# A change to a kernel

A Trainium2 kernel in Tile. Each change is traced through the code before it is run; then its result is given, and at the end why.

## The inputs

From the reference program:

~~~python
D_MODEL = 1024
BATCH = 1
SEQ = 1024
DEPTH = 2
MIX_WIDTH = D_MODEL
MLA_WIDTH = D_MODEL // 2
SSM_WIDTH = MIX_WIDTH - MLA_WIDTH
V_HEAD = 64
N_HEADS = MLA_WIDTH // V_HEAD
QK_NOPE = 64
QK_ROPE = 32
Q_LORA = D_MODEL // 4
KV_LORA = D_MODEL // 8
ROPE_BASE = 10000.0
Q_BLOCK = 128
ATTN_SCALE = 1.0 / math.sqrt(QK_NOPE + QK_ROPE)
SSM_CH = 16
SSM_GROUPS = SSM_WIDTH // SSM_CH
SSM_STATE = 64
STEP_MIN = 0.001
STEP_MAX = 0.1
OFF_KV = Q_LORA
OFF_KR = OFF_KV + KV_LORA
OFF_SSM = OFF_KR + QK_ROPE
IN_WIDTH = OFF_SSM + SSM_WIDTH
N_EXPERT_GROUPS = 4
EXPERTS_PER_GROUP = 8
N_EXPERTS = N_EXPERT_GROUPS * EXPERTS_PER_GROUP
TOP_K = 2
D_EXPERT = D_MODEL // 4
DISPATCH_BLOCK = 128
PLE_DIM = 256
EPS = 1e-6
kernel_name = "hymba_mla_s5_hiermoe_ple"
~~~

The reference program's inputs, by name, type and shape:

~~~text
x: float32 [1, 1024, 1024]
p: float32 [2, 1, 1024, 256]
positions: int32 [1, 1024]
g_mix_norm: float32 [2, 1024]
w_in: float32 [2, 1024, 928]
g_q_lat: float32 [2, 256]
w_q_up: float32 [2, 256, 768]
g_kv_lat: float32 [2, 128]
w_kv_up: float32 [2, 128, 1024]
ssm_a_re: float32 [2, 32, 64]
ssm_a_im: float32 [2, 32, 64]
ssm_b_re: float32 [2, 32, 64, 16]
ssm_b_im: float32 [2, 32, 64, 16]
ssm_c_re: float32 [2, 32, 16, 64]
ssm_c_im: float32 [2, 32, 16, 64]
ssm_d: float32 [2, 32, 16]
ssm_log_step: float32 [2, 32]
w_glu: float32 [2, 512, 512]
b_glu: float32 [2, 512]
g_attn_out: float32 [2, 512]
g_ssm_out: float32 [2, 512]
w_out: float32 [2, 1024, 1024]
g_moe_norm: float32 [2, 1024]
w_group_router: float32 [2, 1024, 4]
b_group_router: float32 [2, 4]
w_expert_router: float32 [2, 1024, 32]
b_expert_router: float32 [2, 32]
w_exp_gate: float32 [2, 32, 1024, 256]
w_exp_up: float32 [2, 32, 1024, 256]
w_exp_down: float32 [2, 32, 256, 1024]
g_ple_norm: float32 [2, 1024]
w_ple_gate: float32 [2, 1024, 1024]
w_ple_proj: float32 [2, 256, 1024]
g_final: float32 [1024]
~~~

## The kernel

This version passes the check below. Parts that the changes do not touch are left out, as marked.

~~~python
import math
from contextlib import ExitStack
import numpy as np
import concourse.bass as bass
import concourse.tile as tile
from concourse import mybir
from concourse.bass import ds
from concourse.masks import make_identity
F32 = mybir.dt.float32
F32R = mybir.dt.float32r
BF = mybir.dt.bfloat16
I32 = mybir.dt.int32
AF = mybir.ActivationFunctionType
OP = mybir.AluOpType
AX = mybir.AxisListType
PSUM = bass.MemoryType.PSUM
DRAM = bass.MemoryType.DRAM
D = 1024
S = 1024
NL = 2
NT = 8
H = 8
EPS = 1e-6
INW = 928
NG, NCH, NST = 32, 16, 64
NE, DE = 32, 256
NX = 3
NA = 6
NR = (14, 15)
SB = 1
NOV = 16
NS, E0 = 5, 8
NCOL = NE + NX + NOV
PD = 256
SCALE = 1.0 / math.sqrt(96.0)
TWO_PI_HI = 6.28125
TWO_PI_MID = float(np.float32(np.float16(2 * math.pi - TWO_PI_HI)))
TWO_PI_LO = 2 * math.pi - TWO_PI_HI - TWO_PI_MID
MAGIC = 12582912.0
def body(ctx, tc, io, out, dbg=None):
    nc = tc.nc
    V, A, G, T = nc.vector, nc.scalar, nc.gpsimd, nc.tensor
    dma = nc.sync.dma_start
    stop = dbg.get("stop") if dbg else None
    def r(ap):
        return ap.bitcast(F32)
    def pool(name, bufs, side, **kw):
        return tc.alloc_tile_pool(name=name, bufs=bufs, side=side, reuse_waits="tile", **kw)
    def bcast_row(ap, n):
        return bass.AP(tensor=ap.tensor, offset=ap.offset, ap=[[0, 128], [1, n]])
    const = ctx.enter_context(tc.tile_pool(name="const", bufs=1, side="left"))
    dram = ctx.enter_context(tc.tile_pool(name="dram", bufs=1, space=DRAM))
    st = ctx.enter_context(tc.tile_pool(name="st", bufs=4, side="left"))
    junk = ctx.enter_context(tc.tile_pool(name="junk", bufs=1, side="left"))
    ps = ctx.enter_context(tc.tile_pool(name="ps", bufs=2, space=PSUM))
    def big():
        return ps.tile([128, 1024], F32, name="big", tag="big")
    def trp():
        return ps.tile([128, 512], F32, name="trp", tag="trp")
    def accp():
        return ps.tile([128, 512], F32, name="accp", tag="accp")
    def dump(name, ap):
        if dbg is not None and name in dbg:
            dma(dbg[name], ap)
    hmid = [dram.tile([S, D], F32, name=f"hmid{l}") for l in range(NL)]
    hnext = dram.tile([S, D], F32, name="hnext")
    y2 = [dram.tile([2 * S, D], F32, name=f"y2{l}") for l in range(NL)]
    ysd = dram.tile([S, 512], F32, name="ysd")
    ppd = dram.tile([S, D], F32, name="ppd")
    btd = [dram.tile([128, NG, 128], F32, name=f"btd{l}") for l in range(NL)]
    cmd = [dram.tile([128, NG, 128], F32, name=f"cmd{l}") for l in range(NL)]
    ttd = [dram.tile([128, NG, 128], F32, name=f"ttd{l}") for l in range(NL)]
    kd = [dram.tile([8, 128, 128], F32, name=f"kd{l}") for l in range(NL)]
    cosd = [dram.tile([128, NG // 2, 128], F32, name=f"cosd{l}") for l in range(NL)]
    sind = [dram.tile([2, 128, NG // 2, 128], F32, name=f"sind{l}") for l in range(NL)]
    tview = lambda d: d.rearrange("(p t) c -> p t c", t=NT)
    ident = const.tile([128, 128], F32)
    make_identity(nc, ident)
    identb = const.tile([128, 128], BF)
    V.tensor_copy(identb, ident)
    nhalf = const.tile([128, 8], F32)
    V.memset(nhalf, -0.5)
    maskb = const.tile([128, 128], BF)
    trib = const.tile([128, 128], BF)
    onesb = const.tile([128, 128], BF)
    V.memset(onesb, 1.0)
    iota128 = const.tile([128, 128], F32)
    pcol = const.tile([128, 1], F32)
    sg = const.tile([128, 1], F32)
    code = const.tile([128, 2, NT], F32)
    desc4 = const.tile([128, 4], F32)
    desc32 = const.tile([128, 32], F32)
    edyn = const.tile([128, NE], F32)
    epos = const.tile([128, NE], F32)
    thr7 = const.tile([128, 7], F32)
    iov = const.tile([128, NX + NOV], F32)
    mask16 = const.tile([128, 16], F32)
    fold = const.tile([128, 64], F32)
    qtab = const.tile([128, S], F32)
    ktab = const.tile([128, NT, 64], F32)
    def iota(t_, pattern, base, cm):
        G.iota(t_, pattern, base=base, channel_multiplier=cm, allow_small_or_imprecise_dtypes=True)
# ... lines 103 to 114 left out
    V.tensor_scalar(trib, iota128, pcol, None, op0=OP.is_gt)
# ... lines 116 to 119 left out
    def rsqrt(dst, src, scale, bias):
        n = src.shape[1]
        m = st.tile([128, n], F32, name="rsq_m")
        G.tensor_scalar(m, src, scale, bias, op0=OP.mult, op1=OP.add)
        G.tensor_tensor(dst, m, nhalf[:, :n], OP.pow)
    def rms_col(src, n, name, scale=None, dst=None):
        ss = st.tile([128, 1], F32, name=name + "ss")
        jk = junk.tile([128, n], BF, name="junk", tag="junk")
        A.activation(jk, src, AF.Square, accum_out=ss)
        rs = dst if dst is not None else st.tile([128, 1], F32, name=name + "rs")
        rsqrt(rs, ss, scale if scale else 1.0 / n, EPS)
        return rs
    def split(Hd, Ld, src):
        A.activation(Hd, src, AF.Copy)
        V.tensor_tensor(Ld, src, r(Hd), OP.subtract)
    def wsplit(Hd, Ld, raw, g):
        if g is None:
            A.activation(Hd, raw, AF.Copy)
            V.tensor_tensor(Ld, raw, r(Hd), OP.subtract)
        else:
            A.activation(Hd, raw, AF.Copy, scale=g)
            V.scalar_tensor_tensor(Ld, raw, g, r(Hd), op0=OP.mult, op1=OP.subtract)
    def load_raw(stage, src, n, bufs=2):
        raw = stage.tile([128, n], F32, name="wraw", bufs=bufs)
        dma(raw, src)
        return raw
    def load_split(w, raw, g):
        wsplit(w[:, 0], w[:, 1], raw, g)
        return w
    def load_wide(wpool, stage, src, n, gcol, name, k0=0, k1=None, tiles=None, bufs=2):
        tiles = [] if tiles is None else tiles
        for k in range(k0, k1 or src.shape[0] // 128):
            raw = load_raw(stage, src[128 * k:128 * k + 128], n, bufs)
            tiles.append(load_split(wpool.tile([128, 2, n], F32R, name=f"{name}{k}", bufs=1), raw, gcol(k)))
        return tiles
    def transpose_split(xt, src, nk):
        for k4 in range(0, nk, 4):
            n = min(4, nk - k4)
            tp = trp()
            for k in range(n):
                T.transpose(tp[:, 128 * k:128 * k + 128], src[:, 128 * (k4 + k):128 * (k4 + k) + 128], ident)
            fl = lambda x: x.rearrange("p k c -> p (k c)")
            split(fl(xt[:, 0, k4:k4 + n]), fl(xt[:, 1, k4:k4 + n]), tp[:, 0:128 * n])
    def mm3(dst, xt, w, nk, c0, c1):
        for k in range(nk):
            xh, xl = xt[:, 0, k], xt[:, 1, k]
            wh, wl = w[k][:, 0, c0:c1], w[k][:, 1, c0:c1]
            T.matmul(dst, xh, wh, start=(k == 0), stop=False)
            T.matmul(dst, xh, wl, start=False, stop=False)
            T.matmul(dst, xl, wh, start=False, stop=(k == nk - 1))
    def step(gen, n=1):
        for _ in range(n):
            try:
                next(gen)
            except StopIteration:
                return False
        return True
    def drain(gen):
        while True:
            try:
                next(gen)
            except StopIteration as e:
                return e.value
    def reduce_angle(p, ang, n, name="ang_k"):
        k = p.tile([128, n], F32, name=name)
        V.tensor_scalar(k, ang, 1.0 / (2 * math.pi), MAGIC, op0=OP.mult, op1=OP.add)
        V.tensor_scalar(k, k, -MAGIC, None, op0=OP.add)
        for c in (TWO_PI_HI, TWO_PI_MID, TWO_PI_LO):
            V.scalar_tensor_tensor(ang, k, -c, ang, op0=OP.mult, op1=OP.add)
        V.tensor_scalar(ang, ang, math.pi, -math.pi, op0=OP.min, op1=OP.max)
    def sincos(p, ang, n):
        s = p.tile([128, n], F32, name="sc_s")
        c = p.tile([128, n], F32, name="sc_c")
        A.activation(s, ang, AF.Sin)
        V.scalar_tensor_tensor(c, ang, -1.0, ang, op0=OP.mult, op1=OP.max)
        V.tensor_scalar(c, c, -1.0, math.pi / 2, op0=OP.mult, op1=OP.add)
        A.activation(c, c, AF.Sin)
        return s, c
    gcols = []
    def gains(l):
        raw = st.tile([35, 128], F32, name="graw", bufs=1)
        pos = 0
        for nm, n in (("g_mix_norm", 8), ("g_q_lat", 2), ("g_kv_lat", 1), ("g_attn_out", 4),
                      ("g_ssm_out", 4), ("g_moe_norm", 8), ("g_ple_norm", 8)):
            dma(raw[pos:pos + n], io[nm][l].rearrange("(k p) -> k p", p=128))
            pos += n
        tp = trp()
        T.transpose(tp[:, 0:35], raw, ident[0:35, 0:35])
        gc = const.tile([128, 35], F32, name=f"gc{l}")
        V.tensor_copy(gc, tp[:, 0:35])
        gcols.append(gc)
    decay = const.tile([128, NL * NG], F32, name="decay")
    def rope_gen(side):
        rp = pool("rope", 1, side)
        colc = rp.tile([128, 128], F32, name="colc")
        cold = rp.tile([128, 128], F32, name="cold")
# ... lines 216 to 225 left out
        fcol = rp.tile([128, 2], F32, name="fcol")
        V.tensor_copy(fcol, tp[:, 0:256:128])
        tab = rp.tile([128, S], F32, name="tab")
        for q in range(2):
            cs_ = slice(512 * q, 512 * q + 512)
            ang = rp.tile([128, 512], F32, name="ang")
            posi = rp.tile([128, 512], I32, name="posi")
# ... lines 233 to 249 left out
    def cmul(eng, p, dr, di, ar, ai, br, bi, shape, name, eng2=None, tags=None):
        e2 = eng2 or eng
        tg = tags or (name + "x", name + ("y" if eng2 else "x"))
        t = p.tile([128] + shape, F32, name=tg[0])
        eng.tensor_tensor(dr, ar, br, OP.mult)
        eng.tensor_tensor(t, ai, bi, OP.mult)
        eng.tensor_tensor(dr, dr, t, OP.subtract)
        t2 = p.tile([128] + shape, F32, name=tg[1])
        e2.tensor_tensor(di, ar, bi, OP.mult)
        e2.tensor_tensor(t2, ai, br, OP.mult)
        e2.tensor_tensor(di, di, t2, OP.add)
    def s5_setup(l, side):
        LG = NG
        HG = LG // 2
        adma = nc.scalar.dma_start
        sp = pool("s5a", 1, side)
        par = sp.tile([128, 8, LG], F32, name="par")
        pai = sp.tile([128, 8, LG], F32, name="pai")
        Fr = sp.tile([128, 8, LG], F32, name="Fr")
        Fi = sp.tile([128, 8, LG], F32, name="Fi")
        bs1 = sp.tile([128, LG, NCH], F32, name="bs1")
        bs2 = sp.tile([128, LG, NCH], F32, name="bs2")
        cs1 = sp.tile([128, LG, NCH], F32, name="cs1")
        cs2 = sp.tile([128, LG, NCH], F32, name="cs2")
        dv = sp.tile([128, LG // 4, NCH], F32, name="dv")
        zt = sp.tile([16, 112], F32, name="zt")
        wc = sp.tile([128, 14, HG], F32, name="wc")
        s1 = pool("s5p", 1, side)
        nv = iter(range(100))
        def sv():
            return s1.tile([128, LG], F32, name=f"sv{next(nv)}")
        raw = s1.tile([LG, 4, NST], F32, name="lraw")
# ... lines 282 to 286 left out
        craw = s1.tile([128, 4, 128], F32, name="craw")
        adma(craw[:, :, 0:64], io["ssm_c_re"][l].rearrange("(b g) h p -> (g h) b p", b=4))
        adma(craw[:, :, 64:128], io["ssm_c_im"][l].rearrange("(b g) h p -> (g h) b p", b=4))
        braw = s1.tile([LG, 2, NST * NCH], F32, name="braw")
# ... lines 291 to 320 left out
        A.activation(gh(cs1), tp, AF.Copy, scale=sg)
# ... lines 322 to 347 left out
        pdr = s1.tile([128, 8, LG], F32, name="pdr")
        pdi = s1.tile([128, 8, LG], F32, name="pdi")
# ... lines 350 to 362 left out
        pr, pi = cs, sn
# ... lines 364 to 376 left out
        elo = sb.tile([128, 2, HG, 16], F32, name="elo", bufs=1)
        ehi = sb.tile([128, 2, HG, 8], F32, name="ehi", bufs=1)
# ... lines 379 to 388 left out
        def table(gb):
# ... lines 390 to 392 left out
            bl = sb.tile([128, 4, 8, NCH], F32, name="bl")
            t1 = sb.tile([128, 4, 8, NCH], F32, name="blt")
# ... lines 395 to 397 left out
            cm = sb.tile([128, 4, 9, NCH], F32, name="cm9")
            t2 = sb.tile([128, 4, 8, NCH], F32, name="cmt")
# ... lines 400 to 407 left out
            bt = sb.tile([128, 4, 128], F32, name="btc")
# ... lines 409 to 416 left out
            ks = sb.tile([128, 128], F32, name="ks")
# ... lines 418 to 421 left out
        def rotation(q):
# ... lines 423 to 426 left out
            er = sb.tile(sh, F32, name="bl")
            ei = sb.tile(sh, F32, name="cmt")
            cmul(V, sb, er, ei, hb(0), hb(1), lb(0), lb(1), [4, 8, 16], "", eng2=G, tags=("blt", "cm9"))
            en = sb.tile(sh, F32, name="btc")
# ... lines 431 to 446 left out
    class P1:
        def __init__(self, l, hin):
            self.l, self.hin, self.x = l, hin, {}
        def a(self, t, pool_, bufs):
            ht = pool_.tile([128, D], F32, name="ht", bufs=bufs)
            dma(ht, self.hin[:, t, :])
            rs = rms_col(ht, D, "h")
            V.tensor_scalar(ht, ht, rs, None, op0=OP.mult)
            self.x[t] = ht
        def b(self, t, pool_):
            xt = pool_.tile([128, 2, 8, 128], F32R, name="xt", bufs=2)
            transpose_split(xt, self.x[t], 8)
            self.x[t] = xt
        def mm(self, t, w):
            pz = big()
            mm3(pz[:, 0:416], self.x[t], w, 8, 0, 416)
            mm3(pz[:, 512:1024], self.x[t], w, 8, 416, INW)
            self.x[t] = pz
        def c(self, t, p1, zu):
            pz = self.x[t]
            zl = p1.tile([128, 416], F32, name="zl")
            A.activation(zl, pz[:, 0:416], AF.Copy)
            V.tensor_copy(zu[:, :, t, :], pz[:, 512:1024].rearrange("p (g h) -> p g h", h=NCH))
            self.x[t] = zl
        def d(self, t, p1):
# ... lines 472 to 474 left out
            zs = p1.tile([128, 512], F32, name="zs")
            V.tensor_scalar(zs[:, 0:256], zl[:, 0:256], rq, None, op0=OP.mult)
            V.tensor_scalar(zs[:, 256:384], zl[:, 256:384], rk, None, op0=OP.mult)
            ka = p1.tile([128, 32], F32, name="ka")
            kb = p1.tile([128, 32], F32, name="kb")
# ... lines 480 to 485 left out
        def e(self, t, lat, kk0):
            zs = self.x.pop(t)
            tp = trp()
            for k in range(4):
                T.transpose(tp[:, 128 * k:128 * k + 128], zs[:, 128 * k:128 * k + 128], ident)
            split(lat[:, 0, :, t::8], lat[:, 1, :, t::8], tp[:, 0:384].rearrange("p (k c) -> p k c", c=128))
            split(kk0[64:128, 0, t::8], kk0[64:128, 1, t::8], tp[64:128, 384:512])
    def first_pools(side):
        kp = pool("kka", 1, side)
        return kp, kp.tile([128, 2, S], F32R, name="kk0"), pool("win", 1, side)
    nxt = None
    hsrc = io["x"][0]
    for l in range(NL):
        hrows_in = hsrc
        hin = tview(hsrc)
        X, Y = ("left", "right") if l % 2 == 0 else ("right", "left")
        zup = pool("zu", 1, X)
        zu = zup.tile([128, NG, NT, NCH], F32, name="zu")
        latp = pool("lat", 1, X)
        lat = latp.tile([128, 2, 3, S], F32R, name="lat")
# ... lines 506 to 541 left out
        wq = p2a.tile([128, 2, 2, 8, 128], F32R, name="wq")
        wk = p2a.tile([128, 2, 2, 512], F32R, name="wk")
# ... lines 544 to 548 left out
        for j in range(2):
            raw = p1.tile([128, 512], F32, name="wraw")
# ... lines 551 to 557 left out
        vt = p2.tile([128, NT, 512], F32, name="vt")
        oo = p2.tile([128, NT, 512], F32, name="oo")
        kk = [kk0] + [p2.tile([128, 2, S], F32R, name=f"kk{i}") for i in (1, 2)]
# ... lines 561 to 563 left out
        qh, rv, pts = {}, {}, {}
        def v_proj(i):
            pv = accp()
            cs_ = slice(128 * i, 128 * i + 128)
            T.matmul(pv, lat[:, 0, 2, cs_], wk[:, 0, 1], start=True, stop=False)
            T.matmul(pv, lat[:, 0, 2, cs_], wk[:, 1, 1], start=False, stop=False)
            T.matmul(pv, lat[:, 1, 2, cs_], wk[:, 0, 1], start=False, stop=True)
            V.tensor_copy(vt[:, i, :], pv)
        def k_proj(j, c):
            cc = slice(512 * c, 512 * c + 512)
            pk = accp()
            T.matmul(pk, wk[:, 0, 0, 128 * j:128 * j + 128], lat[:, 0, 2, cc], start=True, stop=False)
            T.matmul(pk, wk[:, 0, 0, 128 * j:128 * j + 128], lat[:, 1, 2, cc], start=False, stop=False)
            T.matmul(pk, wk[:, 1, 0, 128 * j:128 * j + 128], lat[:, 0, 2, cc], start=False, stop=True)
            for hh in range(2):
                kt = kk[(2 * j + hh) % 3]
                src = pk[64 * hh:64 * hh + 64]
                A.activation(kt[0:64, 0, cc], src, AF.Copy)
                V.tensor_tensor(kt[0:64, 1, cc], src, r(kt[0:64, 0, cc]), OP.subtract)
        def q_proj(h, c):
            cc = slice(512 * c, 512 * c + 512)
            if c == 0:
                qh[h] = p2.tile([128, 2, S], F32R, name="qq", bufs=2)
            pq = accp()
            for k in range(2):
                T.matmul(pq, wq[:, 0, k, h], lat[:, 0, k, cc], start=(k == 0), stop=False)
                T.matmul(pq, wq[:, 0, k, h], lat[:, 1, k, cc], start=False, stop=False)
                T.matmul(pq, wq[:, 1, k, h], lat[:, 0, k, cc], start=False, stop=(k == 1))
            qf = p2.tile([128, 512], F32, name="qf")
            V.tensor_tensor(qf, pq, qtab[:, cc], OP.mult)
            split(qh[h][:, 0, cc], qh[h][:, 1, cc], qf)
        sps, prs = {}, {}
        def s_mm(h, i):
# ... lines 597 to 607 left out
            if i == 0:
                rv[h] = p2.tile([128, NT], F32, name="rinv", bufs=2)
            mx = st.tile([128, 1], F32, name="mx")
            V.reduce_max(mx, sp_[:, 0:n], AX.X, negate=True)
            pr_ = p2.tile([128, S], F32, name="pr", bufs=2)
            A.activation(pr_[:, 0:n], sp_[:, 0:n], AF.Exp, bias=mx, accum_out=rv[h][:, i:i + 1])
            prs[h, i] = pr_
        def t_mm(h, i):
            if i % 2 == 0:
                pts[h, i // 2] = p2.tile([128, 8, 256], F32, name="pt", bufs=2)
# ... lines 618 to 629 left out
        def pv_mm(h, ic):
# ... lines 631 to 640 left out
            ot = p2.tile([128, 256], F32, name="ot", bufs=2)
# ... lines 642 to 649 left out
        def attn_norm(ymp, t):
            ra = rms_col(oo[:, t, :], 512, "a")
            ats[t] = ymp.tile([128, 512], F32, name=f"at{t}")
            V.tensor_scalar(ats[t], oo[:, t, :], ra, None, op0=OP.mult)
        def glu_gen(l, ymp, p4a):
            yms = [ymp.tile([128, 512], F32, name=f"ym{t}") for t in range(NT)]
            xts = {}
            wg = [p4a.tile([128, 2, 512], F32R, name=f"wglu{k}", bufs=1) for k in range(4)]
            raws = []
            for k2 in range(2):
                raw = p4a.tile([128, 2, 512], F32, name="wraw")
                dma(raw, io["w_glu"][l].rearrange("(k p) c -> p k c", p=128)[:, 2 * k2:2 * k2 + 2])
                raws += [raw[:, 0], raw[:, 1]]
            bglu = p4a.tile([128, 512], F32, name="bglu", bufs=1)
# ... lines 664 to 672 left out
            def tr(t):
                xts[t] = p4a.tile([128, 2, 4, 128], F32R, name="yT")
                transpose_split(xts[t], yms[t], 4)
            tr(0)
            yield
            for t in range(NT):
# ... lines 679 to 682 left out
                th = p4a.tile([128, 512], F32, name="th")
# ... lines 684 to 690 left out
        zq = p2.tile([128, 128], F32, name="zq")
        V.memset(zq, 0.0)
        f4 = lambda x: x.rearrange("p g c -> p (g c)")
        def s5_gen():
            for gb in range(8):
                gs = slice(4 * gb, 4 * gb + 4)
                tl = {}
                for nm in ("bt", "cm", "tt", "cos", "sin"):
                    tl[nm] = p3.tile([128, 4, 128], F32, name="s5" + nm, bufs=1 if nm in ("cm", "tt") else 2)
# ... lines 700 to 709 left out
                u = p3.tile([128, 4, 128], F32, name="u", bufs=1)
# ... lines 711 to 715 left out
                va = p3.tile([128, 4, 128], F32, name="va", bufs=1)
                vb = p3.tile([128, 4, 128], F32, name="vb", bufs=1)
# ... lines 718 to 726 left out
                xa = p3.tile([128, 4, 128], F32, name="xa", bufs=1)
                xb = p3.tile([128, 4, 128], F32, name="vb", bufs=1)
# ... lines 729 to 738 left out
                yo = p3.tile([128, NT, 4, NCH], F32, name="va", bufs=1)
# ... lines 740 to 754 left out
        for n, (h, i) in enumerate(steps):
# ... lines 756 to 786 left out
            if (h, i) == (H - 1, 2):
                for k in range(2):
                    wout.append(load_split(woA.tile([128, 2, D], F32R, name=f"wout{k}"), raws[k], gc[:, 11 + k:12 + k]))
# ... lines 790 to 799 left out
        ewA = pool("ewA", NA, Y)
        ew = Experts(nc, io, l, ewA, NR[l])
        woB = pool("woB", 1, Y)
        wtiles = [woB.tile([128, 2, D], F32R, name=f"wo{k}") for k in range(6)]
        order = [2, 3, 4, 5, 1, 0]
        raws = []
        for k in (2, 4, 6):
            raw = ewA.tile([128, 2, D], F32, name="w8")
            dma(raw, io["w_out"][l].rearrange("(k p) c -> p k c", p=128)[:, k:k + 2])
            raws += [raw[:, 0], raw[:, 1]]
        for k in range(2, 8):
            wout.append(load_split(wtiles[order[k - 2]], raws[k - 2], gc[:, 11 + k:12 + k]))
            if k in (3, 5):
                step(glu)
        yms = drain(glu)
        w = wout
        p4a.release()
        p4 = pool("p4", 2, X)
        rsm = lgp.tile([128, NT], F32, name="rsm")
        brt = lgp.tile([128, 36], F32, name="brt")
        gmo = lgp.tile([128, 8], F32, name="gmo")
# ... lines 821 to 824 left out
        wrt = p4.tile([128, 8, 36], F32, name="wrt", bufs=1)
        for nm, c0, c1 in (("w_group_router", 0, 4), ("w_expert_router", 4, 36)):
            for h_ in range(2):
                dma(wrt[:, 4 * h_:4 * h_ + 4, c0:c1], io[nm][l].rearrange("(h p k) c -> h p k c", h=2, k=4)[h_])
        hrow = hmid[l].rearrange("(t p) c -> p t c", p=128)
        xts, hts = {}, {}
        mc = Moe(tc, io, l, gmo, rsm, hmid[l], y2[l], lgp, p4, ew, locals_=dict(
            ident=ident, trib=trib, onesb=onesb, iota128=iota128, code=code, desc4=desc4, desc32=desc32,
            thr7=thr7, iov=iov, edyn=edyn, epos=epos), trp=trp, accp=accp, big=big)
        def p4_b(t):
            ht = p4.tile([128, D], F32, name="ht", bufs=4)
            dma(ht, hrows_in[128 * t:128 * t + 128, :])
            hts[t] = ht
        def p4_c(t):
            xt2 = p4.tile([128, 2, 8, 128], F32R, name="xt")
            transpose_split(xt2[:, :, 0:4], ats[t], 4)
            transpose_split(xt2[:, :, 4:8], yms[t], 4)
            xts[t] = xt2
        def p4_d(t):
            ht = hts[t]
            po = big()
            for c0 in (0, 512):
                mm3(po[:, c0:c0 + 512], xts[t], w, 8, c0, c0 + 512)
                V.tensor_tensor(ht[:, c0:c0 + 512], ht[:, c0:c0 + 512], po[:, c0:c0 + 512], OP.add)
            del xts[t]
            dma(hrow[:, t, :], ht)
            rms_col(ht, D, "m", dst=rsm[:, t:t + 1])
        def p4_e(t):
            ht = hts.pop(t)
            xnt = p4.tile([128, 8, 128], F32, name="xnt")
            pl = accp()
            for k4 in (0, 4):
                tp = trp()
                for k in range(4):
                    T.transpose(tp[:, 128 * k:128 * k + 128], ht[:, 128 * k4 + k:128 * k4 + 512:4], ident)
                A.activation(xnt[:, k4:k4 + 4].rearrange("p k c -> p (k c)"), tp, AF.Copy)
                for k in range(k4, k4 + 4):
                    T.matmul(pl[:, 0:36], xnt[:, k], wrt[:, k], start=(k == 0), stop=(k == 7))
            lg = p4.tile([128, 36], F32, name="lg")
            V.scalar_tensor_tensor(lg, pl[:, 0:36], rsm[:, t:t + 1], brt, op0=OP.mult, op1=OP.add)
            mc.choose(t, lg)
        p4_b(0)
        p4_b(1)
        p4_c(0)
        V.tensor_tensor(wrt, wrt, gmo[:, :, None].to_broadcast([128, 8, 36]), OP.mult)
        for t in range(NT):
# ... lines 871 to 877 left out
            if t in (2, 3):
                ew.prefetch(t - 2, E0 + t - 2)
        woB.release()
        p4_e(NT - 1)
        p4.release()
        ymp.release()
        woA.release()
        ewB = pool("ewB", NR[l] - NA, Y)
        ew.add(ewB)
        rt = pool("rt", 1, X)
        mo = pool("mo", 2, X)
        rtb = pool("rtb", 1, X)
        mc.__dict__.update(rt=rt, mo=mo, rtb=rtb)
        pin = tview(io["p"][l, 0])
        pts = {}
        def pproj(wpj, t):
            pt = pts.pop(t, None)
            if pt is None:
                pt = mo.tile([128, PD], F32, name="sl")
                dma(pt, pin[:, t, :])
            pT = mo.tile([128, 4, 2, 128], F32R, name="xgT")[:, 0:2]
            transpose_split(pT, pt, 2)
            pp = big()
            for c0 in (0, 512):
                mm3(pp[:, c0:c0 + 512], pT, wpj, 2, c0, c0 + 512)
            pe = mo.tile([128, D], F32, name="yo")
            A.activation(pe, pp, AF.Copy)
            dma(tview(ppd)[:, t, :], pe)
        wpj = []
        for k in range(2):
            raw = mo.tile([128, D], F32, name="yo")
            dma(raw, io["w_ple_proj"][l][128 * k:128 * k + 128])
            wpj.append(load_split(ewB.tile([128, 2, D], F32R, name="w8"), raw, None))
        mc.start()
        for t in range(4):
            pproj(wpj, t)
        wple = []
        fill = [None, None]
        def extra(b):
            if b == 4:
                rtb.release()
                if l + 1 < NL:
                    fill[0] = s5_setup(l + 1, X)
                    step(fill[0], 2)
            if fill[0] and not step(fill[0]):
                fill[0] = None
            if b < 29:
                return
            if b == 29:
                assert fill[0] is None
                fill[1] = pool("wpj", 1, X)
                for t in range(4, NT):
                    pts[t] = fill[1].tile([128, PD], F32, name=f"pin{t}")
                    dma(pts[t], pin[:, t, :])
            if b < 33:
                for k, raw in raws:
                    wple.append(load_split(ewA.tile([128, 2, D], F32R, name="w8"), raw, gc[:, 27 + k:28 + k]))
            elif b == 33:
                for k, raw in raws:
                    fill.append(load_split(fill[1].tile([128, 2, D], F32R, name=f"wpj{k}"), raw, None))
            if b < 34:
                src, k0 = {29: ("w_ple_gate", 0), 30: ("w_ple_gate", 2), 31: ("w_ple_gate", 4), 32: ("w_ple_proj", 0),
                           33: ("w_ple_gate", 6)}[b]
                raws[:] = [(k, load_raw(fill[1], io[src][l][128 * k:128 * k + 128], D)) for k in (k0, k0 + 1)]
        raws = []
        mc.experts(extra)
        ewB.release()
        hmv = tview(hmid[l])
        y2v = y2[l].rearrange("(p t k) d -> p t k d", t=NT, k=2)
        last = l == NL - 1
        p6 = pool("p6", 2, Y)
        ov = tview(out[0]) if last else tview(hnext)
        hts = {}
        def p6_l(t):
            ht = pre.pop("ht") if "ht" in pre else p6.tile([128, D], F32, name="ht", bufs=4)
            dma(ht, hmv[:, t, :])
            yt = pre.pop("yt") if "yt" in pre else p6.tile([128, 2, D], F32, name="yt")
            dma(yt, y2v[:, t])
            hts[t] = [ht, yt]
        def p6_a(t):
            ht, yt = hts[t]
            V.tensor_tensor(ht, ht, yt[:, 0], OP.add)
            V.tensor_tensor(ht, ht, yt[:, 1], OP.add)
            rs = rms_col(ht, D, "e")
            V.tensor_scalar(yt[:, 0], ht, rs, None, op0=OP.mult)
        def p6_b(t):
            xt = pre.pop("xt") if "xt" in pre else p6.tile([128, 2, 8, 128], F32R, name="xt")
            transpose_split(xt, hts[t][1][:, 0], 8)
            hts[t][1] = xt
        def p6_c(t):
# ... lines 968 to 971 left out
            for c0 in (0, 512):
                cs_ = slice(c0, c0 + 512)
                pp = p6.tile([128, 512], F32, name="pp")
                dma(pp, tview(ppd)[:, t, cs_])
                th = p6.tile([128, 512], F32, name="th", bufs=1)
# ... lines 977 to 983 left out
        pre = {nm: p6.tile(sh, dt, name=nm, bufs=n) for nm, sh, dt, n in (
# ... lines 985 to 993 left out
        for k, raw in raws:
            w.append(load_split(p6.tile([128, 2, D], F32R, name=f"wpg{k}", bufs=1), raw, gc[:, 27 + k:28 + k]))
# ... lines 996 to 999 left out
        if last:
            gfp = pool("gf", 1, X)
            gf = gfp.tile([128, D], F32, name="gf")
# ... lines 1003 to 1030 left out
class Experts:
    def __init__(self, nc, io, l, first, n):
        self.nc, self.io, self.l, self.n = nc, io, l, n
        self.pools = [first]
        self.ready = {}
        self.i = 0
    def add(self, p):
        self.pools.append(p)
    def tile(self, second):
        p = self.pools[1 if second or self.i % self.n >= NA else 0]
        self.i += 1
        return p.tile([128, 2048], F32, name="w8")
    def load(self, e, second=False):
        dma = self.nc.sync.dma_start
        def sel(nm):
            a = self.io[nm][self.l]
            return a[e] if isinstance(e, int) else a[ds(e, 1)].rearrange("o k f -> (o k) f")
        gu = []
        for k0 in (0, 4):
            wt = self.tile(second).rearrange("p (a k c) -> p a k c", a=2, c=DE)
# ... lines 1051 to 1053 left out
        wd = self.tile(second).rearrange("p (k c) -> p k c", c=D)
        dma(wd, sel("w_exp_down").rearrange("(k p) f -> p k f", p=128))
        return gu, wd
    def prefetch(self, p, e):
        self.ready[p] = self.load(e)
class Moe:
    def __init__(self, tc, io, l, gmo, rsm, hm, y2, lgp, p4, ew, locals_, trp, accp, big):
        self.__dict__.update(tc=tc, nc=tc.nc, io=io, l=l, gmo=gmo, rsm=rsm, hm=hm, y2=y2, lgp=lgp, p4=p4, ew=ew,
                             trp=trp, accp=accp, big=big)
        self.__dict__.update(locals_)
        self.blk = 0
        self.scat = []
        self.vals = None
    def choose(self, t, lg):
        nc = self.nc
        V, A, G, T = nc.vector, nc.scalar, nc.gpsimd, nc.tensor
        if t == 0:
            def t_(shape, name, dt=F32):
                return self.lgp.tile([128] + shape, dt, name=name)
            self.EE = t_([2, NT, 32], "EE")
            self.Mb = t_([NT, 32], "Mb", BF)
            self.ww = t_([2, NT], "ww")
            self.pos = t_([2, NT], "pos")
            self.vals = (self.code, self.ww, self.rsm[:, None, :].to_broadcast([128, 2, NT]))
            self.ps0 = self.accp()
        EE, Mb, ww, pos = self.EE, self.Mb, self.ww, self.pos
        f = lambda n, name: self.p4.tile([128, n], F32, name=name)
        gl, el = lg[:, 0:4], lg[:, 4:36]
        gm, ng, gi, gp = f(1, "gm"), f(1, "ng"), f(1, "gi"), f(1, "gp")
        geq, gx, em, qe = f(4, "geq"), f(4, "gx"), f(32, "em"), f(32, "qe")
        V.reduce_max(gm, gl, AX.X)
        G.tensor_scalar(ng, gm, -1.0, None, op0=OP.mult)
        V.scalar_tensor_tensor(geq, gl, gm, self.desc4, op0=OP.is_equal, op1=OP.mult)
        V.reduce_max(gi, geq, AX.X)
        V.tensor_scalar(geq, geq, gi, -1e30, op0=OP.is_lt, op1=OP.mult)
        V.tensor_tensor(em.rearrange("p (g e) -> p g e", e=8), el.rearrange("p (g e) -> p g e", e=8),
                        geq[:, :, None].to_broadcast([128, 4, 8]), OP.add)
        A.activation(gx, gl, AF.Exp, bias=ng, accum_out=gp)
        mm = []
        for k in range(2):
            m, mi = f(1, f"m{k}"), f(1, "mi")
            V.reduce_max(m, em, AX.X)
            mm.append(m)
            V.scalar_tensor_tensor(qe, em, m, self.desc32, op0=OP.is_equal, op1=OP.mult)
            V.reduce_max(mi, qe, AX.X)
            V.tensor_scalar(EE[:, k, t], qe, mi, None, op0=OP.is_equal)
            if k == 0:
                V.scalar_tensor_tensor(em, EE[:, 0, t], -1e30, em, op0=OP.mult, op1=OP.add)
        V.tensor_tensor(Mb[:, t], EE[:, 0, t], EE[:, 1, t], OP.add)
        pr = self.accp()
        for j in range(t):
            T.matmul(pr[:, 0:32], self.onesb, Mb[:, j], start=(j == 0), stop=False)
        T.matmul(pr[:, 0:32], self.trib, Mb[:, t], start=(t == 0), stop=True)
        tmp = self.p4.tile([128, 2, 32], F32, name="tmpk")
        V.tensor_tensor(tmp, EE[:, :, t], pr[:, None, 0:32].to_broadcast([128, 2, 32]), OP.mult)
        V.reduce_sum(pos[:, :, t], tmp, AX.X)
        dl, den = f(1, "dlt"), f(1, "wden")
        V.tensor_tensor(dl, mm[1], mm[0], OP.subtract)
        A.activation(dl, dl, AF.Exp)
        V.tensor_scalar(den, dl, 1.0, None, op0=OP.add)
        V.tensor_tensor(den, den, gp, OP.mult)
        V.reciprocal(ww[:, 0, t:t + 1], den)
        V.tensor_tensor(ww[:, 1, t:t + 1], ww[:, 0, t:t + 1], dl, OP.mult)
        R = self.p4.tile([128, 2, 3, NS], F32, name="R0")
        for i, v in enumerate(self.vals):
            V.tensor_tensor(R[:, :, i], EE[:, :, t, E0:E0 + NS], v[:, :, t, None].to_broadcast([128, 2, NS]), OP.mult)
        for k in range(2):
            oh = self.p4.tile([128, 128], F32, name="oh")
            (V if k else G).tensor_scalar(oh, self.iota128, pos[:, k, t:t + 1], None, op0=OP.is_equal)
            T.matmul(self.ps0[:, 0:3 * NS], oh, R[:, k].rearrange("p a b -> p (a b)"), start=(t == 0 and k == 0),
                     stop=(t == NT - 1 and k == 1), skip_group_check=True)
    def columns(self, ps_, n, c0):
        V, A = self.nc.vector, self.nc.scalar
        V.tensor_scalar(self.drow[:, c0:c0 + n], ps_[:, 0:n], -1.0, None, op0=OP.add)
        V.tensor_scalar(self.trow[:, c0:c0 + n], self.drow[:, c0:c0 + n], 1, None, op0=OP.arith_shift_right)
        A.activation(self.wsl[:, :, c0:c0 + n], ps_[:, n:3 * n].rearrange("p (a b) -> p a b", a=2), AF.Copy)
    def start(self):
        rt = self.rt
        self.drow = rt.tile([128, NCOL], I32, name="drow")
        self.trow = rt.tile([128, NCOL], I32, name="trow")
        self.wsl = rt.tile([128, 2, NCOL], F32, name="wsl")
        self.order = rt.tile([128, 32 + NOV], I32, name="ord")
        self.nrem = rt.tile([128, 1], I32, name="nrem")
        self.xgs = [rt.tile([128, D], F32, name=f"xg{i}") for i in range(4)]
        for x in self.xgs:
            self.nc.gpsimd.memset(x, 0.0)
        self.columns(self.ps0, NS, 0)
    def route(self):
        nc = self.nc
        V, A, G, T = nc.vector, nc.scalar, nc.gpsimd, nc.tensor
        EE, Mb, ww, pos, order = self.EE, self.Mb, self.ww, self.pos, self.order
        def t_(shape, name, dt=F32):
            return self.rtb.tile([128] + shape, dt, name=name)
# ... lines 1147 to 1156 left out
        V.scalar_tensor_tensor(ov, nov, 1.0, self.edyn, op0=OP.min, op1=OP.mult)
        dn = t_([32], "dn")
        V.tensor_tensor(dn, self.edyn, ov, OP.subtract)
        pn, po = t_([32], "pn"), t_([32], "po")
# ... lines 1161 to 1169 left out
        V.scalar_tensor_tensor(place, pn, float(NS), self.edyn, op0=OP.add, op1=OP.mult)
# ... lines 1171 to 1178 left out
        tmp = t_([2, NT, 32], "tmp")
        def per_token(dst, tab):
            V.tensor_tensor(tmp, EE, tab[:, None, None, :].to_broadcast([128, 2, NT, 32]), OP.mult)
            V.reduce_sum(dst, tmp, AX.X)
        pt = t_([2, NT], "ptok")
        per_token(pt, place)
        yield
        ND = NE - NS
        EP = t_([2, NT, ND], "EP")
        V.tensor_tensor(EP, pt[:, :, :, None].to_broadcast([128, 2, NT, ND]),
                        self.iota128[:, None, None, NS:NE].to_broadcast([128, 2, NT, ND]), OP.is_equal)
        R = t_([2, NT, 3, ND], "R")
        for i, v in enumerate(self.vals):
            (G if i == 1 else V).tensor_tensor(R[:, :, :, i], EP, v[:, :, :, None].to_broadcast([128, 2, NT, ND]), OP.mult)
        def slots(src, rhs, n, c0):
            ps_ = self.accp()
            for k in range(2):
                for t in range(NT):
                    oh = self.rtb.tile([128, 128], F32, name="oh", bufs=4)
                    (V if (t % 4) else G).tensor_scalar(oh, self.iota128, src[:, k, t:t + 1], None, op0=OP.is_equal)
                    T.matmul(ps_[:, 0:3 * n], oh, rhs(k, t), start=(k == 0 and t == 0), stop=(k == 1 and t == NT - 1))
            self.columns(ps_, n, c0)
# ... lines 1201 to 1209 left out
        pend = t_([32], "pend")
# ... lines 1211 to 1219 left out
        V.tensor_scalar(eid, eid, 31.0, None, op0=OP.min)
# ... lines 1221 to 1235 left out
        V.tensor_scalar(h1, hi, 1.0, None, op0=OP.is_equal)
# ... lines 1237 to 1240 left out
        V.scalar_tensor_tensor(oc, oc, 1.0, df, op0=OP.add, op1=OP.add)
        V.tensor_scalar(h1, hi, 0.0, None, op0=OP.is_gt)
        V.tensor_tensor(oc, oc, h1, OP.mult)
        V.tensor_scalar(oc, oc, -1.0, None, op0=OP.add)
        NW = NX + NOV
        C = t_([2, NT, NW], "C")
# ... lines 1247 to 1253 left out
    def gather(self, col):
        xg = self.xgs[self.blk % len(self.xgs)]
        self.blk += 1
        self.nc.gpsimd.indirect_dma_start(
            out=xg, out_offset=None, in_=self.hm, in_offset=bass.IndirectOffsetOnAxis(ap=self.trow[:, col:col + 1], axis=0),
            bounds_check=S - 1, oob_is_err=False)
        return xg
    def xpose(self, xg):
        T, V = self.nc.tensor, self.nc.vector
        xgT = self.mo.tile([128, 8, 128], F32, name="xgT")
        gmo = self.gmo
        for k4 in (0, 4):
            tp = self.trp()
            for k in range(4):
                T.transpose(tp[:, 128 * k:128 * k + 128], xg[:, 128 * k4 + k:128 * k4 + 512:4], self.ident)
            V.tensor_tensor(xgT[:, k4:k4 + 4], tp.rearrange("p (k c) -> p k c", c=128),
                            gmo[:, k4:k4 + 4, None].to_broadcast([128, 4, 128]), OP.mult)
        return xgT
    def up(self, xgT, wgu, col):
        nc, mo = self.nc, self.mo
        pg = self.accp()
        for k in range(8):
            nc.tensor.matmul(pg.rearrange("p (a c) -> p a c", a=2), xgT[:, k], wgu[k], start=(k == 0), stop=(k == 7))
        rstd = self.wsl[:, 1, col:col + 1]
        sl = mo.tile([128, DE], F32, name="sl")
        nc.scalar.activation(sl, pg[:, 0:DE], AF.Silu, scale=rstd)
        hd = mo.tile([128, DE], F32, name="hd")
        nc.vector.scalar_tensor_tensor(hd, pg[:, DE:512], rstd, sl, op0=OP.mult, op1=OP.mult)
        return hd
    def down(self, hd, wd, col):
        nc, mo, tc = self.nc, self.mo, self.tc
        T = nc.tensor
# ... lines 1286 to 1288 left out
        hT = mo.tile([128, 2, 128], F32, name="hT")
        nc.scalar.activation(hT.rearrange("p k c -> p (k c)"), tp[:, 0:256], AF.Copy)
        py = self.big()
        for c0 in (0, 512):
            for k in range(2):
                T.matmul(py[:, c0:c0 + 512], hT[:, k], wd[:, k, c0:c0 + 512], start=(k == 0), stop=(k == 1))
        yo = mo.tile([128, D], F32, name="yo")
        ia = nc.scalar.activation(yo[:, 0:512], py[:, 0:512], AF.Copy, scale=self.wsl[:, 0, col:col + 1])
        iv = nc.vector.tensor_scalar(yo[:, 512:1024], py[:, 512:1024], self.wsl[:, 0, col:col + 1], None, op0=OP.mult)
        self.last = (ia.ins, iv.ins)
# ... lines 1299 to 1304 left out
    def experts(self, extra):
        nc, tc, ew = self.nc, self.tc, self.ew
        V = nc.vector
# ... lines 1308 to 1312 left out
        def expert_at(j):
            return nc.values_load(self.order[0:1, j:j + 1], engines=(mybir.EngineType.SP,), min_val=0, max_val=NE - 1)
        def load(p):
            if p < NE and p not in ws:
                ws[p] = ew.ready[p] if p in ew.ready else ew.load(E0 + p if p < NS else expert_at(p), p >= NE - (4, 2)[self.l])
        def stage_t(b):
            if b < nb:
                xT[b] = self.xpose(xg.pop(b))
# ... lines 1321 to 1343 left out
        drow, trow, wsl, order, mo = self.drow, self.trow, self.wsl, self.order, self.mo
# ... lines 1345 to 1347 left out
        with tc.For_i(0, nrem, 1):
# ... lines 1349 to 1351 left out
            for dst, c0 in ((drow, col), (trow, col), (wsl[:, 0], col), (wsl[:, 1], col), (order, NE)):
                tt = mo.tile([128, NOV], dst.dtype, name="shf" + ("i" if dst.dtype == I32 else "f"))
                V.tensor_copy(tt[:, 0:n], dst[:, c0 + 1:c0 + 1 + n])
                V.tensor_copy(dst[:, c0:c0 + n], tt[:, 0:n])
_INS = ["x", "p", "positions", "g_mix_norm", "w_in", "g_q_lat", "w_q_up", "g_kv_lat", "w_kv_up",
# ... lines 1357 to 1360 left out
_OUTS = [((1, S, D), "float32")]
def kernel(**inputs):
# ... lines 1363 to 1365 left out
    arrays, io = {}, {}
    for name in _INS:
        a = np.ascontiguousarray(inputs[name])
        arrays[f"in_{name}_dram"] = a
        io[name] = nc.dram_tensor(f"in_{name}_dram", a.shape, mybir.dt.from_np(a.dtype), kind="ExternalInput").ap()
    out = nc.dram_tensor("out_0_dram", _OUTS[0][0], mybir.dt.from_np(np.dtype(_OUTS[0][1])), kind="ExternalOutput").ap()
# ... lines 1372 to 1376 left out
~~~

## The check

Each version is built for the chip and then run in the instruction-level simulator with its race detector on. The run must end, and the outputs must be finite and agree with the reference within bounds. A version can fail by a data race, a semaphore race, a deadlock, NaN or inf, wrong values, a read of memory that it has not written, or a refusal by the build. The simulator fills memory that was never written with NaN and refuses most reads of bytes that still belong to an earlier tile. Tile gives a tile its slot at its first write; tiles of one tag take their slots in the order in which the code first writes them, while other ready work may be reordered; a deadlock over slots is found when the kernel is built. The race detector takes semaphore waits and drains, with what follows from them, as order. Queue order serves between TensorE's matmuls and transposes, except in the row-tile case below; on another engine it does not order a compute instruction's write after an earlier compute instruction's read, whatever the distance. It also counts as data races, when nothing orders them, two engines on one PSUM bank and 32-partition quadrant, reads included; two matmuls from different row tiles of one tiling mode into one bank and quadrant; and two Pool instructions in which different Q7 cores both read or both write the same 16 partitions, the cores being counted from each operand's start partition. A wait on an engine's compute instruction covers its earlier compute instructions. Most reads of SBUF or PSUM bytes last written under another tensor's name are refused, padding included.

## Change 1, to the kernel above

~~~diff
--- before.py
+++ after.py
@@ -166,7 +166,8 @@
             wh, wl = w[k][:, 0, c0:c1], w[k][:, 1, c0:c1]
             T.matmul(dst, xh, wh, start=(k == 0), stop=False)
             T.matmul(dst, xh, wl, start=False, stop=False)
-            T.matmul(dst, xl, wh, start=False, stop=(k == nk - 1))
+            last = T.matmul(dst, xl, wh, start=False, stop=(k == nk - 1))
+        return last.ins
     def step(gen, n=1):
         for _ in range(n):
             try:
@@ -831,6 +832,8 @@
         mc = Moe(tc, io, l, gmo, rsm, hmid[l], y2[l], lgp, p4, ew, locals_=dict(
             ident=ident, trib=trib, onesb=onesb, iota128=iota128, code=code, desc4=desc4, desc32=desc32,
             thr7=thr7, iov=iov, edyn=edyn, epos=epos), trp=trp, accp=accp, big=big)
+        pin = tview(io["p"][l, 0])
+        pins = [lgp.tile([128, PD], F32, name=f"pin{j}") for j in range(4)]
         def p4_b(t):
             ht = p4.tile([128, D], F32, name="ht", bufs=4)
             dma(ht, hrows_in[128 * t:128 * t + 128, :])
@@ -844,14 +847,17 @@
             ht = hts[t]
             po = big()
             for c0 in (0, 512):
-                mm3(po[:, c0:c0 + 512], xts[t], w, 8, c0, c0 + 512)
+                end = mm3(po[:, c0:c0 + 512], xts[t], w, 8, c0, c0 + 512)
                 V.tensor_tensor(ht[:, c0:c0 + 512], ht[:, c0:c0 + 512], po[:, c0:c0 + 512], OP.add)
+                if t > 1:
+                    with tc.issue_after(end):
+                        (mc.slot if c0 else mc.rank)(t - 2)
             del xts[t]
             dma(hrow[:, t, :], ht)
             rms_col(ht, D, "m", dst=rsm[:, t:t + 1])
         def p4_e(t):
             ht = hts.pop(t)
-            xnt = p4.tile([128, 8, 128], F32, name="xnt")
+            xnt = p4.tile([128, 8, 128], F32, name="xnt", bufs=1)
             pl = accp()
             for k4 in (0, 4):
                 tp = trp()
@@ -875,26 +881,33 @@
             p4_d(t)
             if t:
                 p4_e(t - 1)
-            if t in (2, 3):
-                ew.prefetch(t - 2, E0 + t - 2)
+            if t == 2:
+                ew.prefetch(0, E0)
+            elif t == 3:
+                raw = ewA.tile([128, 2, D], F32, name="w8")
+                dma(raw, io["w_ple_proj"][l].rearrange("(k p) c -> p k c", p=128))
+                wpj = [ewA.tile([128, 2, D], F32R, name="w8") for k in range(2)]
+                for j in range(4):
+                    dma(pins[j], pin[:, j, :])
+            elif t in (4, 5):
+                load_split(wpj[t - 4], raw[:, t - 4], None)
         woB.release()
         p4_e(NT - 1)
+        for t in (NT - 2, NT - 1):
+            mc.rank(t)
+            mc.slot(t)
         p4.release()
         ymp.release()
         woA.release()
         ewB = pool("ewB", NR[l] - NA, Y)
         ew.add(ewB)
+        ew.i += 3
         rt = pool("rt", 1, X)
         mo = pool("mo", 2, X)
         rtb = pool("rtb", 1, X)
         mc.__dict__.update(rt=rt, mo=mo, rtb=rtb)
-        pin = tview(io["p"][l, 0])
-        pts = {}
         def pproj(wpj, t):
-            pt = pts.pop(t, None)
-            if pt is None:
-                pt = mo.tile([128, PD], F32, name="sl")
-                dma(pt, pin[:, t, :])
+            pt = pins[t % 4]
             pT = mo.tile([128, 4, 2, 128], F32R, name="xgT")[:, 0:2]
             transpose_split(pT, pt, 2)
             pp = big()
@@ -903,11 +916,6 @@
             pe = mo.tile([128, D], F32, name="yo")
             A.activation(pe, pp, AF.Copy)
             dma(tview(ppd)[:, t, :], pe)
-        wpj = []
-        for k in range(2):
-            raw = mo.tile([128, D], F32, name="yo")
-            dma(raw, io["w_ple_proj"][l][128 * k:128 * k + 128])
-            wpj.append(load_split(ewB.tile([128, 2, D], F32R, name="w8"), raw, None))
         mc.start()
         for t in range(4):
             pproj(wpj, t)
@@ -926,9 +934,9 @@
             if b == 29:
                 assert fill[0] is None
                 fill[1] = pool("wpj", 1, X)
-                for t in range(4, NT):
-                    pts[t] = fill[1].tile([128, PD], F32, name=f"pin{t}")
-                    dma(pts[t], pin[:, t, :])
+                for j in range(4):
+                    pins[j] = lgp.tile([128, PD], F32, name=f"pin{j}")
+                    dma(pins[j], pin[:, 4 + j, :])
             if b < 33:
                 for k, raw in raws:
                     wple.append(load_split(ewA.tile([128, 2, D], F32R, name="w8"), raw, gc[:, 27 + k:28 + k]))
@@ -1066,7 +1074,7 @@
         self.vals = None
     def choose(self, t, lg):
         nc = self.nc
-        V, A, G, T = nc.vector, nc.scalar, nc.gpsimd, nc.tensor
+        V, A, G = nc.vector, nc.scalar, nc.gpsimd
         if t == 0:
             def t_(shape, name, dt=F32):
                 return self.lgp.tile([128] + shape, dt, name=name)
@@ -1076,7 +1084,8 @@
             self.pos = t_([2, NT], "pos")
             self.vals = (self.code, self.ww, self.rsm[:, None, :].to_broadcast([128, 2, NT]))
             self.ps0 = self.accp()
-        EE, Mb, ww, pos = self.EE, self.Mb, self.ww, self.pos
+            self.pend = {}
+        EE, Mb, ww = self.EE, self.Mb, self.ww
         f = lambda n, name: self.p4.tile([128, n], F32, name=name)
         gl, el = lg[:, 0:4], lg[:, 4:36]
         gm, ng, gi, gp = f(1, "gm"), f(1, "ng"), f(1, "gi"), f(1, "gp")
@@ -1100,13 +1109,6 @@
             if k == 0:
                 V.scalar_tensor_tensor(em, EE[:, 0, t], -1e30, em, op0=OP.mult, op1=OP.add)
         V.tensor_tensor(Mb[:, t], EE[:, 0, t], EE[:, 1, t], OP.add)
-        pr = self.accp()
-        for j in range(t):
-            T.matmul(pr[:, 0:32], self.onesb, Mb[:, j], start=(j == 0), stop=False)
-        T.matmul(pr[:, 0:32], self.trib, Mb[:, t], start=(t == 0), stop=True)
-        tmp = self.p4.tile([128, 2, 32], F32, name="tmpk")
-        V.tensor_tensor(tmp, EE[:, :, t], pr[:, None, 0:32].to_broadcast([128, 2, 32]), OP.mult)
-        V.reduce_sum(pos[:, :, t], tmp, AX.X)
         dl, den = f(1, "dlt"), f(1, "wden")
         V.tensor_tensor(dl, mm[1], mm[0], OP.subtract)
         A.activation(dl, dl, AF.Exp)
@@ -1117,6 +1119,19 @@
         R = self.p4.tile([128, 2, 3, NS], F32, name="R0")
         for i, v in enumerate(self.vals):
             V.tensor_tensor(R[:, :, i], EE[:, :, t, E0:E0 + NS], v[:, :, t, None].to_broadcast([128, 2, NS]), OP.mult)
+        self.pend[t] = R
+    def rank(self, t):
+        V, T = self.nc.vector, self.nc.tensor
+        pr = self.ps0[:, 32 * t + 32:32 * t + 64]
+        for j in range(t):
+            T.matmul(pr, self.onesb, self.Mb[:, j], start=(j == 0), stop=False, skip_group_check=True)
+        T.matmul(pr, self.trib, self.Mb[:, t], start=(t == 0), stop=True, skip_group_check=True)
+        tmp = self.p4.tile([128, 2, 32], F32, name="tmpk")
+        V.tensor_tensor(tmp, self.EE[:, :, t], pr[:, None, :].to_broadcast([128, 2, 32]), OP.mult)
+        V.reduce_sum(self.pos[:, :, t], tmp, AX.X)
+    def slot(self, t):
+        V, G, T = self.nc.vector, self.nc.gpsimd, self.nc.tensor
+        R, pos = self.pend.pop(t), self.pos
         for k in range(2):
             oh = self.p4.tile([128, 128], F32, name="oh")
             (V if k else G).tensor_scalar(oh, self.iota128, pos[:, k, t:t + 1], None, op0=OP.is_equal)
~~~

### Trace

1. Hunks in order.
- `mm3` returns its last matmul instruction.
- `pin` moves up; four `lgp` tiles `pin0..3`, [128,256] fp32.
- `p4_d` calls `mc.rank(t-2)` after the c0=0 half and `mc.slot(t-2)` after the c0=512 half, for t>1, under `tc.issue_after(end)`.
- `xnt` goes to `bufs=1`.
- The second prefetch is dropped; t=3 takes three `ewA` "w8" tiles (`raw`, two `wpj`) and loads `pins`; t=4,5 run `load_split`.
- After the loop: `rank`/`slot` for 6 and 7; `ew.i += 3`.
- `pproj` reads `pins[t % 4]`; the old `wpj` load from `ewB` is removed.
- At b=29 `pins[j]` is reallocated and loaded with rows 4+j.
- `choose` is split: `rank` now writes `ps0[:, 32t+32:32t+64]`, `slot` writes `ps0[:, 0:15]`; `R` is held in `pend`.

2. PSUM placement. `ps0 = accp()` is [128,512] fp32, 2048 bytes per partition, one bank. `slot` writes columns 0:15 (`3 * NS`). `rank(0)` writes 32:64, `rank(3)` 128:160, `rank(7)` 256:288. All are in bounds and disjoint by column. All outputs span 128 partitions, so both groups share the bank and all four quadrants. Before the change `pr` had its own `accp()` tile.

3. Order of calls. Loop t=2: `rank(0)`, `slot(0)`, then `p4_e(1)`. t=3: `rank(1)`, `slot(1)`. t=7: `rank(5)`, `slot(5)`. Tail: `rank(6)`, `slot(6)`, `rank(7)`, `slot(7)`. Is `slot(t)` forced after `rank(t)`? Yes by data: `oh` reads `pos[:, k, t]`, which `rank(t)` produces from its own matmul output. Is `slot(t)` after `slot(t-1)`? They write the same columns of one tile, so Tile keeps that write order. The Trainium skill, TensorE page, states that matmuls start and end in program order on the PE queue.

4. Flags. In `rank(t)` the first matmul has `start=(j == 0)` for t≥1, and `start=(t == 0)` for t=0, so every `rank` opens with start set. In `slot` only t=0, k=0 has start; `stop` comes at t=7, k=1. The slot group is therefore open while `rank(1)` to `rank(7)` start in the same bank. Does such a start disturb the slot sum? Trainium skill, PSUM page, states that a starting matmul clears the written-bits over the whole 2 KiB bank on the quadrants it writes, and that a later non-starting matmul overwrites where the bit is clear; two open groups in one bank and quadrant that both start give wrong sums with no error.

5. Run by hand, columns 0:15, with S(t,k) the product `oh`ᵀ·`R[:, k]`.
- `rank(0)` starts, clears the bank, writes 32:64.
- `slot(0)`: k=0 starts and writes S(0,0); k=1 adds S(0,1).
- `rank(1)` j=0 starts: bits of columns 0:15 are cleared, the data stays.
- `slot(1)` k=0 has no start and finds clear bits: it overwrites all 128×15 elements with S(1,0); k=1 adds S(1,1). Tile 0's part is gone.
- The last trip settles the final content whatever the earlier interleave: `rank(7)` starts, and `slot(7)` must follow it through `pos[:, :, 7]`. Either `slot(7)` k=0 overwrites, or an earlier slot matmul after that start does. `rank(7)` needs `Mb[:, 0]` for its first matmul and is traced after `slot(6)` on the same bank; in traced order only S(7,0)+S(7,1) remains.

6. Can the scheduler save the sum? It would need every `rank` start ahead of `slot(0)`. `rank(1)` is tied by `issue_after` to the first half of `p4_d(3)`, `rank(5)` to `p4_d(7)`. `slot(0)` reads `R0`, which has two slots, and `choose(2)` needs that slot back. `rank(3)` is issued behind `p4_d(5)`, and its `trib` matmul needs `choose(3)`. Its start would have to precede `slot(0)` yet it sits on a bank the traced order chains. The loss holds on the schedule the code gives.

7. Do the rank values suffer? Inside one `rank(t)` group no slot matmul carries start, except `slot(0)` k=0, which follows the finished `rank(0)`. `tmp` reads `pr` right after. `pos` stays right.

8. Consequence. `columns(self.ps0, NS, 0)` sets `drow = ps - 1`, `trow = drow >> 1`, and copies `wsl`. Slots of experts 8..12 filled by tokens of tiles 0..6 now read 0, so `drow = -1`, the value an empty slot already has in the passing code. `gather` skips them with `bounds_check=S - 1, oob_is_err=False`, and `xgs` is zeroed, so the expert compute stays finite. With 2048 assignments over 32 experts, about 64 per expert, roughly 5 × 56 = 280 rows of `y2` lose their writer.

9. Who reads those rows? `p6_l` runs `dma(yt, y2v[:, t])` over all 2048 rows of `y2[l]`, a DRAM tile. The printed lines show no clearing of `y2`; the scatter is in the omitted part of `down`, and `route` is partly omitted. `route`'s `EP` compares with `iota128[..., NS:NE]`, so it covers places 5..31 only and does not refill columns 0..4. Rows never written hold NaN in the simulator; `p6_a` adds `yt[:, 0]` and `yt[:, 1]` into `ht`, then `rms_col` squares it. The lost sum shows up as NaN in `ht`, or as an unwritten read at the DMA, before any comparison of values.

10. Build. Both groups carry `skip_group_check=True`, so the group check is waived. PSUM use falls: `accp` now holds `ps0` and `pl`, two slots. `ps0` is first written at `rank(0)` instead of `choose(0)`. Vector reads of `pr` and PE writes to the same bank are inside one tile, which Tile serialises.

11. `R0` slots (`p4` bufs=2). `choose(t)` writes R(t); R(t-2) is read by `slot(t-2)` in `p4_d(t)`, traced before `p4_e(t)` in trip t+1. In the tail R6 and R7 are both live, two slots, and R5 was freed in `p4_d(7)`. No cycle. `xnt` with one buffer is written and consumed inside `p4_e`.

12. `ewA` slots (NA=6, 8 KiB each). Three `raws` are consumed by `load_split` before the loop. Prefetch takes 3, t=3 takes 3 more: six live at most. `raw` frees at t=5, `wpj` after `pproj(wpj, 3)`. Counter: `ew.i` is 3, then 6, so the next loads go to `ewB` (8 or 9 slots, now with no `wpj` in them). Tile assigns slots by wait; `load(1)` falls to `ew.load(E0 + 1)` since it is absent from `ready`. The expert loop is omitted.

13. `pins`. Written at t=3 before `pproj` 0..3; rewritten at b=29 as new tiles with rows 4..7, and `t % 4` maps 4..7 to 0..3. `lgp` grows by 4 KiB per buffer, `xnt` gives back 4 KiB; `lgp`'s depth is omitted, so no total can be formed.

14. Weighing. No race or deadlock is shown; a space refusal cannot be excluded but is unsupported. The certain fault is `rank`'s start clearing the bits of the open slot group in `ps0`. It drops routing entries, so rows of `y2` stay unwritten and are summed into `ht`. NaN is the expected first sign; an unwritten-read report or finite wrong values, if omitted lines clear `y2`, rank below.

Verdict before the run: it produces NaN or inf (chance of passing: 5 in 100).

### Result

The version produced NaN or inf.

~~~text
NonfiniteError: y20_72 has 14336 nan elements, 5.46875%
~~~

## Trying a fix

Steps 4, 5 and 9 found it: `rank` starts clear the open slot group in `ps0`. The 14336 elements of `y20_72` are 14 rows of 1024; 5.46875% makes the base 262144, likely one `y2v[:, t]` read. `rank` needs its own bank.

~~~diff
--- before.py
+++ after.py
@@ -1123,8 +1123,8 @@
     def rank(self, t):
         V, T = self.nc.vector, self.nc.tensor
-        pr = self.ps0[:, 32 * t + 32:32 * t + 64]
+        pr = self.accp()[:, 0:32]
         for j in range(t):
-            T.matmul(pr, self.onesb, self.Mb[:, j], start=(j == 0), stop=False, skip_group_check=True)
-        T.matmul(pr, self.trib, self.Mb[:, t], start=(t == 0), stop=True, skip_group_check=True)
+            T.matmul(pr, self.onesb, self.Mb[:, j], start=(j == 0), stop=False)
+        T.matmul(pr, self.trib, self.Mb[:, t], start=(t == 0), stop=True)
         tmp = self.p4.tile([128, 2, 32], F32, name="tmpk")
         V.tensor_tensor(tmp, self.EE[:, :, t], pr[:, None, :].to_broadcast([128, 2, 32]), OP.mult)
~~~

Every `rank` start now falls in a bank other than that of `ps0`, so `slot` sums all eight tiles. `accp` has two slots: `ps0` keeps one from `slot(0)` on, and `pr` and `pl` take turns in the other, each read out before the next is first written, so no cycle appears. PSUM does not grow. The remaining risk is a fault in the second layer or the left-out lines, which the NaN stop may have hidden. Chance of passing: 85 in 100.

The patched version passed the check.

The run confirms the separate `pr` tile in the simulator; the patched version was not run on a chip. The patch cures the fault and keeps the delayed `rank` and `slot`. It gives up the placement in spare columns of `ps0`: `pr` and `pl` again share an `accp` slot. Dropping `skip_group_check=True` in `rank` was not tested alone. Setting start in that bank only at `rank(0)` could serve instead, also untried.

## Why change 1 failed

The Trainium skill, PSUM page, states the deciding rule: a starting matmul clears the written-bits of the whole 2 KiB bank on its quadrants, and a later matmul without start overwrites where the bit is clear. Before the change `pr = self.accp()` gave the rank sums a tile and bank of their own, so no start fell under the open slot sum. The overwrite is measured on trn2, with no error raised, so a chip would give wrong values (not run).

The trace in hindsight. The forecast was right. Steps 4 and 5 decided it, and steps 8 and 9 carried it to unwritten `y2` rows. Step 10's "PSUM use falls" is false: the tag `accp` has two slots in `ps` (`bufs=2`) before and after the change, and only the number of tiles that take turns in them falls.

Step 8's "roughly 5 × 56 = 280 rows" assumed even routing; the message shows 14 of 256 rows in one read and gives no total. Step 9 rested on the left-out scatter in `down`; the result settles that the sign is NaN, reported on `y20_72` itself. Steps 12 and 13 rested on left-out lines; the failing version built, and the patched version passed with the same SBUF tiles, so slots and space held. No second fault showed.

To carry over. When a change moves a matmul group into spare columns of a PSUM tile, check whether another accumulation is still open in that bank and quadrant: a start there clears its written-bits, and disjoint columns do not protect it. Then follow the lost values to the rows they leave unwritten.
